# A change to a kernel

A Trainium2 kernel in Tile for eight cores. Each change is traced through the code before it is run; then its result is given, and at the end why.

## The reference

~~~python
import math
import jax, jax.numpy as jnp
from jax import lax
import numpy as np
D_MODEL = 1024
BATCH = 1
SEQ = 1024
DEPTH = 1
N_MIXERS = 2
N_CONV_LAYERS = (DEPTH + N_MIXERS - 1) // N_MIXERS
N_ATTN_LAYERS = DEPTH // N_MIXERS
CONV_KERNEL = 31
CONV_EXPAND = 2
HEAD_DIM = 128
HEADS_PER_GROUP = D_MODEL // HEAD_DIM
DILATED_GROUPS = ((128, 1), (512, 4), (2048, 16))
N_GROUPS = len(DILATED_GROUPS)
N_TOTAL_HEADS = N_GROUPS * HEADS_PER_GROUP
GROUP_WIDTH = HEADS_PER_GROUP * HEAD_DIM
QKV_WIDTH = N_GROUPS * 3 * GROUP_WIDTH
BLOCK = 128
ALIBI_MAX = 8.0
D_FF = 2816
FFN_KERNEL = 3
EPS = 1e-6
kernel_name = "hybrid_conformer_dilated_attn_convffn"
def rmsnorm(x, g):
    xf = x.astype(jnp.float32)
    y = xf * lax.rsqrt(jnp.mean(xf * xf, axis=-1, keepdims=True) + EPS)
    return (y * g.astype(jnp.float32)).astype(x.dtype)
def layernorm(x, g, b):
    xf = x.astype(jnp.float32)
    mu = jnp.mean(xf, axis=-1, keepdims=True)
    var = jnp.mean(jnp.square(xf - mu), axis=-1, keepdims=True)
    y = (xf - mu) * lax.rsqrt(var + EPS)
    return (y * g.astype(jnp.float32) + b.astype(jnp.float32)).astype(x.dtype)
def causal_dwconv(x, w, b):
    k, c = w.shape
    y = lax.conv_general_dilated(
        x, w.astype(x.dtype)[:, None, :], window_strides=(1,), padding=[(k - 1, 0)],
        dimension_numbers=("NWC", "WIO", "NWC"), feature_group_count=c)
    return y + b.astype(x.dtype)
def conformer_conv_module(h, w_in, b_in, dw, dw_b, ln_g, ln_b, w_out, b_out):
    u = h @ w_in + b_in
    a, g = jnp.split(u, 2, axis=-1)
    u = a * jax.nn.sigmoid(g)
    u = causal_dwconv(u, dw, dw_b)
    u = jax.nn.silu(layernorm(u, ln_g, ln_b))
    return u @ w_out + b_out
def dilated_branch(q, k, v, slopes, window, dilation):
    b, s, h, dh = q.shape
    n_back = window // dilation
    L = s // dilation
    nb = -(-L // BLOCK)
    Lp = nb * BLOCK
    n = b * dilation
    def to_sub(t):
        t = t.reshape(b, L, dilation, h, dh).transpose(0, 2, 1, 3, 4).reshape(n, L, h, dh)
        return jnp.pad(t, ((0, 0), (0, Lp - L), (0, 0), (0, 0)))
    def windows(t):
        t = jnp.pad(t, ((0, 0), (BLOCK, 0), (0, 0), (0, 0))).reshape(n, nb + 1, BLOCK, h, dh)
        return jnp.concatenate([t[:, :-1], t[:, 1:]], axis=2)
    qb = to_sub(q).reshape(n, nb, BLOCK, h, dh).astype(jnp.float32)
    kw = windows(to_sub(k)).astype(jnp.float32)
    vw = windows(to_sub(v)).astype(jnp.float32)
    scores = jnp.einsum("nbqhd,nbkhd->nbhqk", qb, kw) * (dh ** -0.5)
    qi = jnp.arange(BLOCK)[:, None]
    ki = jnp.arange(2 * BLOCK)[None, :]
    delta = qi + BLOCK - ki
    key_idx = jnp.arange(nb)[:, None, None] * BLOCK + ki[None] - BLOCK
    valid = (delta >= 0)[None] & (delta <= n_back)[None] & (key_idx >= 0)
    bias = -slopes.astype(jnp.float32)[:, None, None] * (delta * dilation).astype(jnp.float32)[None]
    scores = jnp.where(valid[None, :, None], scores + bias[None, None], -1e30)
    m = jnp.max(scores, axis=-1, keepdims=True)
    p = jnp.exp(scores - m)
    den = jnp.sum(p, axis=-1)
    lse = (m[..., 0] + jnp.log(den)).transpose(0, 1, 3, 2)
    o = jnp.einsum("nbhqk,nbkhd->nbqhd", p, vw) / den.transpose(0, 1, 3, 2)[..., None]
    o = o.reshape(n, Lp, h, dh)[:, :L].reshape(b, dilation, L, h, dh)
    o = o.transpose(0, 2, 1, 3, 4).reshape(b, s, h, dh)
    lse = lse.reshape(n, Lp, h)[:, :L].reshape(b, dilation, L, h)
    lse = lse.transpose(0, 2, 1, 3).reshape(b, s, h)
    return o, lse
def dilated_attention_mixer(h, w_qkv, q_norm, k_norm, w_out):
    b, s, _ = h.shape
    qkv = (h @ w_qkv).reshape(b, s, N_GROUPS, 3, HEADS_PER_GROUP, HEAD_DIM)
    slopes = jnp.asarray(
        2.0 ** (-ALIBI_MAX * (np.arange(N_TOTAL_HEADS, dtype=np.float32) + 1.0) / N_TOTAL_HEADS),
        dtype=jnp.float32).reshape(N_GROUPS, HEADS_PER_GROUP)
    qn = q_norm.reshape(N_GROUPS, HEADS_PER_GROUP, HEAD_DIM)
    kn = k_norm.reshape(N_GROUPS, HEADS_PER_GROUP, HEAD_DIM)
    outs, lses = [], []
    for g, (window, dilation) in enumerate(DILATED_GROUPS):
        q = rmsnorm(qkv[:, :, g, 0], qn[g])
        k = rmsnorm(qkv[:, :, g, 1], kn[g])
        o, lse = dilated_branch(q, k, qkv[:, :, g, 2], slopes[g], window, dilation)
        outs.append(o)
        lses.append(lse)
    wts = jax.nn.softmax(jnp.stack(lses, axis=0), axis=0)
    o = jnp.sum(wts[..., None] * jnp.stack(outs, axis=0), axis=0)
    return o.astype(h.dtype).reshape(b, s, GROUP_WIDTH) @ w_out
def conv_ffn(h, w_up, dw, dw_b, w_down):
    u = causal_dwconv(h @ w_up, dw, dw_b)
    g, v = jnp.split(u, 2, axis=-1)
    return (jax.nn.silu(g) * v) @ w_down
def setup_float32(seed: int = 0) -> dict:
    key = jax.random.key(0)
    ks = jax.random.split(key, 24)
    f32 = jnp.float32
    nrm = lambda k, shape, scale: jax.random.normal(k, shape, f32) * scale
    D, Lc, La = D_MODEL, N_CONV_LAYERS, N_ATTN_LAYERS
    return {
        "x": jax.random.normal(ks[0], (BATCH, SEQ, D), f32),
        "norm_mix": 1.0 + nrm(ks[1], (DEPTH, D), 0.02),
        "norm_ffn": 1.0 + nrm(ks[2], (DEPTH, D), 0.02),
        "cm_w_in": nrm(ks[3], (Lc, D, CONV_EXPAND * D), D ** -0.5),
        "cm_b_in": nrm(ks[4], (Lc, CONV_EXPAND * D), 0.02),
        "cm_dw": nrm(ks[5], (Lc, CONV_KERNEL, D), CONV_KERNEL ** -0.5),
        "cm_dw_b": nrm(ks[6], (Lc, D), 0.02),
        "cm_ln_g": 1.0 + nrm(ks[7], (Lc, D), 0.02),
        "cm_ln_b": nrm(ks[8], (Lc, D), 0.02),
        "cm_w_out": nrm(ks[9], (Lc, D, D), D ** -0.5),
        "cm_b_out": nrm(ks[10], (Lc, D), 0.02),
        "at_w_qkv": nrm(ks[11], (La, D, QKV_WIDTH), D ** -0.5),
        "at_q_norm": 1.0 + nrm(ks[12], (La, N_TOTAL_HEADS, HEAD_DIM), 0.02),
        "at_k_norm": 1.0 + nrm(ks[13], (La, N_TOTAL_HEADS, HEAD_DIM), 0.02),
        "at_w_out": nrm(ks[14], (La, GROUP_WIDTH, D), GROUP_WIDTH ** -0.5),
        "ff_w_up": nrm(ks[15], (DEPTH, D, 2 * D_FF), D ** -0.5),
        "ff_dw": nrm(ks[16], (DEPTH, FFN_KERNEL, 2 * D_FF), FFN_KERNEL ** -0.5),
        "ff_dw_b": nrm(ks[17], (DEPTH, 2 * D_FF), 0.02),
        "ff_w_down": nrm(ks[18], (DEPTH, D_FF, D), D_FF ** -0.5),
    }
def reference_float32(x, norm_mix, norm_ffn, cm_w_in, cm_b_in, cm_dw, cm_dw_b, cm_ln_g, cm_ln_b,
              cm_w_out, cm_b_out, at_w_qkv, at_q_norm, at_k_norm, at_w_out,
              ff_w_up, ff_dw, ff_dw_b, ff_w_down):
    for i in range(DEPTH):
        h = rmsnorm(x, norm_mix[i])
        j = i // N_MIXERS
        if i % N_MIXERS == 0:
            y = conformer_conv_module(h, cm_w_in[j], cm_b_in[j], cm_dw[j], cm_dw_b[j],
                                      cm_ln_g[j], cm_ln_b[j], cm_w_out[j], cm_b_out[j])
        else:
            y = dilated_attention_mixer(h, at_w_qkv[j], at_q_norm[j], at_k_norm[j], at_w_out[j])
        x = x + y
        x = x + conv_ffn(rmsnorm(x, norm_ffn[i]), ff_w_up[i], ff_dw[i], ff_dw_b[i], ff_w_down[i])
    return x
_drawn_inputs = setup_float32
def setup_float32(seed=0):
    import zlib
    import numpy as np
    out = dict(_drawn_inputs(seed))
    spreads = {}
    factors = {'norm_mix': 4.163,
     'norm_ffn': 4.129,
     'cm_b_in': 4.276,
     'cm_ln_g': 4.179,
     'cm_ln_b': 5.058,
     'cm_b_out': 3.004,
     'ff_dw_b': 4.381,
     'cm_dw_b': 5.21}
    for name, (base, spread) in spreads.items():
        noise = np.random.default_rng([zlib.crc32(name.encode()), seed]).standard_normal(out[name].shape)
        drawn = base * np.exp(spread * noise) if base else spread * noise
        out[name] = __import__('jax').numpy.asarray(drawn.astype(out[name].dtype))
    for name, factor in factors.items():
        out[name] = (out[name] * factor).astype(out[name].dtype)
    return out
def setup_inputs():
    return {k: jnp.asarray(v).astype(jnp.bfloat16) for k, v in setup_float32(0).items()}
def reference(**inputs):
    out = reference_float32(**{k: v.astype(jnp.float32) for k, v in inputs.items()})
    return jax.tree.map(lambda v: v.astype(jnp.bfloat16), out)
~~~

## The kernel

This version passes the check below.

~~~python
from contextlib import ExitStack
import ml_dtypes
import numpy as np
from concourse import bass, mybir
from concourse.libnrt import PhysicalAddress
from concourse.replica_groups import get_dma_mask_from_physical, logical_to_physical_core_id
BF = mybir.dt.bfloat16
F32 = mybir.dt.float32
AF = mybir.ActivationFunctionType
ALU = mybir.AluOpType
ET = mybir.EngineType
EPS = 1e-6
D = 1024
WARM = (6, 3, 3, 0, 2, 3, 2)
NB = 11
SYNC = mybir.DependencyInfo(mybir.DependencyClass.Sync, mybir.DependencyReason.DATA)
def input_shard_spec():
    return {
        "x": (None, ("core_a", "core_b"), None),
        "cm_dw": (None, None, "hbm"),
        "cm_dw_b": (None, "hbm"),
    }
def kernel(tc, ins, outs):
    nc = tc.nc
    x = ins["x"][0]
    out = outs[0][0]
    w_in = ins["cm_w_in"][0].rearrange("(k p) f -> p k f", p=128)
    w_out = ins["cm_w_out"][0].rearrange("(k p) f -> p k f", p=128)
    w_up = ins["ff_w_up"][0].rearrange("(k p) f -> p k f", p=128)
    w_down = ins["ff_w_down"][0].rearrange("(k p) f -> p k f", p=128)
    si = np.tile(np.eye(32), (4, 1))
    odd = (np.arange(128) // 32 % 2)[:, None]
    cst_np = np.concatenate([np.eye(128), si, si * (1 - odd), si * odd], axis=1).astype(ml_dtypes.bfloat16)
    cst_d = nc.inline_tensor(cst_np, name="cst")
    with ExitStack() as es:
        sb = es.enter_context(tc.sbuf_pool(name="sb", bufs=1))
        pp = es.enter_context(tc.psum_pool(name="pp", bufs=4))
        early = tc.sbuf_pool(name="early", bufs=1)
        se = early.__enter__()
        late = []
        def T(shape, dt, name):
            pool = sb
            if name in ("X2", "AA", "HF", "LN", "LZ", "Y"):
                pool = late[0]
            elif name in ("WI", "HT", "DG", "SG", "PT4", "junk", "junk2", "DWR", "DWT", "RB", "GL0", "GL1", "GL2", "GL3"):
                pool = se
            return pool.tile(shape, dt, name=name)
        def PA(dt=F32, n=512):
            return pp.tile([128, n], dt, name="pa", tag="A")
        def PB(dt=F32, n=512):
            return pp.tile([128, n], dt, name="pb", tag="B")
        U = T([128, 4, 296], BF, "U")
        UT = T([128, 8, 128], BF, "UT")
        B2 = T([128, 2, 8, 128], BF, "B2")
        HO, HP = B2[:, 0, :, :], B2[:, 1, :, :]
        HQ = T([128, 8, 260], BF, "HQ")
        HALO = T([128, 8, 2], BF, "HALO")
        A2 = T([128, NB, 128], BF, "A2")
        G = T([128, 4, 8, 256], BF, "G")
        es.enter_context(tc.manual_schedule(engines={ET.PE, ET.DVE, ET.Activation, ET.Pool, ET.SP}))
        X = T([128, 2, D], BF, "X")
        for s in range(2):
            nc.sync.dma_start(out=X[:, s, :], in_=x[s * 128:(s + 1) * 128, :])
        cst = T([128, 224], BF, "cst_sb")
        nc.scalar.dma_start(out=cst[:], in_=cst_d[:, :])
        ident, SI = cst[:, 0:128], cst[:, 128:160]
        SE = [cst[:, 160:192], cst[:, 192:224]]
        PRG = T([8, 128], BF, "PRG")
        PRB = T([12, 128], BF, "PRB")
        PR = T([112, 128], BF, "PR")
        DWR = T([128, 128], BF, "DWR")
        nc.vector.memset(DWR[:], 0.0)
        nc.vector.memset(U[:, :, 288:296], 0.0)
        nc.gpsimd.dma_start(out=PRG[:], in_=ins["norm_mix"][0].rearrange("(k p) -> k p", p=128))
        nc.gpsimd.dma_start(out=DWR[0:124, :], in_=ins["cm_dw"][0].rearrange("k (b p) -> (k b) p", p=128))
        dummy = T([128, 512], BF, "dummy")
        nc.vector.memset(dummy[:], 0.0)
        st = T([128, 8], F32, "st")
        nc.vector.memset(st[:], 1.0)
        ones = T([1, 128], BF, "ones")
        nc.vector.memset(ones[:], 1.0)
        oned = T([128, 128], BF, "oned")
        nc.vector.memset(oned[:], 1.0 / 1024)
        onef = T([128, 128], BF, "onef")
        nc.vector.memset(onef[:], 1.0)
        mhalf = T([128, 4], F32, "mhalf")
        nc.vector.memset(mhalf[:], -0.5)
        ZU = T([128, 32], BF, "ZU")
        nc.vector.memset(ZU[:], 0.0)
        HX = T([128, 8, 2], BF, "HX")
        ZH = T([128, 8, 2], BF, "ZH")
        nc.vector.memset(ZH[:], 0.0)
        tj = T([128, 2], F32, "tj")
        nc.scalar.activation(tj[:, 0:1], st[:, 0:1], AF.Sigmoid)
        h = nc.sync.partition_id() % 2
        vh = nc.vector.partition_id() % 2
        bi = ins["cm_b_in"][0]
        ROW = T([1, 1024], BF, "ROW")
        fdw = ins["ff_dw"][0]
        fdb = ins["ff_dw_b"][0]
        small = []
        for v in range(2):
            small.append((PRB[4 * v:4 * v + 4, :], bi[bass.ds(h * 512 + v * 1024, 512)].rearrange("(k p) -> k p", p=128)))
        small.append((PRB[8:12, :], ins["cm_dw_b"][0].rearrange("(k p) -> k p", p=128)))
        small.append((ROW[:, 0:1024], ins["cm_b_out"][0:1, :]))
        for i, nm in enumerate(("cm_ln_g", "cm_ln_b")):
            for o in range(2):
                hh = h if o == 0 else 1 - h
                small.append((PR[8 * i + 4 * o:8 * i + 4 * o + 4, :], ins[nm][0, bass.ds(hh * 512, 512)].rearrange("(k p) -> k p", p=128)))
        small.append((PR[16:24, :], ins["norm_ffn"][0].rearrange("(k p) -> k p", p=128)))
        for gv in range(2):
            for k in range(3):
                r0 = 24 + gv * 33 + k * 11
                small.append((PR[r0:r0 + 11, :], fdw[k, bass.ds(h * 1408 + gv * 2816, 1408)].rearrange("(b p) -> b p", p=128)))
            r0 = 90 + gv * 11
            small.append((PR[r0:r0 + 11, :], fdb[bass.ds(h * 1408 + gv * 2816, 1408)].rearrange("(b p) -> b p", p=128)))
        def small_loads(n):
            for _ in range(min(n, len(small))):
                dst, src = small.pop(0)
                nc.sync.dma_start(out=dst, in_=src)
        WI = T([128, 8, 2, 512], BF, "WI")
        for c in range(2):
            for gv in (1, 0):
                nc.sync.dma_start(out=WI[:, :, gv, c * 256:(c + 1) * 256], in_=w_in[:, :, bass.ds(h * 512 + gv * 1024 + c * 256, 256)])
                small_loads(3 if gv == 1 and c == 0 else 1)
        hist = []
        def load(dst, src, gate=None):
            i = nc.sync.dma_start(out=dst, in_=src).ins
            if len(hist) >= 2:
                tc.add_manual_dep(i, hist[-2].name, SYNC, reason="throttle")
            if gate is not None:
                tc.add_manual_dep(i, gate.name, SYNC, reason="gate")
            hist.append(i)
        WO = T([128, 8, D], BF, "WO")
        WU = T([128, 8, 2, 1408], BF, "WU")
        WD = T([128, 22, D], BF, "WD")
        wo_pieces = []
        for o in range(2):
            for j in range(2):
                hh = h if o == 0 else 1 - h
                k0 = 4 * o + 2 * j
                wo_pieces.append((WO[:, k0:k0 + 2, :], w_out[:, bass.ds(hh * 4 + 2 * j, 2), :]))
        wu_pieces = []
        for lo, n in ((0, 256), (256, 256), (512, 256), (768, 256), (1024, 384)):
            for gv in range(2):
                wu_pieces.append((WU[:, :, gv, lo:lo + n], w_up[:, :, bass.ds(h * 1408 + gv * 2816 + lo, n)]))
        wd_pieces = []
        for c in range(4):
            for o in range(2):
                hh = h if o == 0 else 1 - h
                wd_pieces.append((WD[:, o * NB:(o + 1) * NB, c * 256:(c + 1) * 256], w_down[:, bass.ds(hh * NB, NB), c * 256:(c + 1) * 256]))
        pieces = wo_pieces + wu_pieces + wd_pieces
        for p_ in pieces[:4]:
            load(*p_)
            small_loads(4)
        def warm(n, cols=512, P=PB):
            w_ = P()
            for _ in range(n):
                nc.tensor.matmul(w_[:, 0:cols], lhsT=dummy[:, 0:128], rhs=dummy[:, 0:cols], start=True, stop=True)
        with tc.collective(
            replica_groups=[list(range(8))],
            shared_outs=[U[:], UT[:], HP, HALO[:], A2[:], G[:]],
            sems=20,
        ) as cc:
            sem_i = [0]
            def next_sem():
                sem_i[0] += 1
                return cc.sems[sem_i[0] - 1]
            def send(arm, rank, dst, src, sem, eight=False):
                base = arm.logical - arm.logical % 8
                pp_ = logical_to_physical_core_id(base + rank, arm.node_id_4)
                pa = PhysicalAddress.from_phys(pp_, node_id=arm.node_id_4)
                mask = get_dma_mask_from_physical(arm.pa.phys, pp_)
                if eight:
                    bits = [e for e in range(16) if mask >> e & 1][-8:]
                    mask = sum(1 << e for e in bits)
                    assert len(bits) == 8
                else:
                    assert mask == 0xFFFF, hex(mask)
                cc.remote_dma(dst, src, remote_sem=sem, pid=pa.pnc, routing_id=pa.rid, dma_engine_mask=mask)
            def rsqrt(dst, src, n=1):
                nc.gpsimd.tensor_tensor(out=dst, in0=src, in1=mhalf[:, 0:n], op=ALU.pow)
            warm(WARM[0])
            junk = T([128, 512], BF, "junk")
            junk2 = T([128, 512], BF, "junk2")
            r1 = T([128, 4], F32, "r1")
            vv = T([128, 4], F32, "vv")
            dg = [T([128, 128], BF, f"dg{s}") for s in range(2)]
            sq = T([128, 4], F32, "sq")
            def sumsq(s):
                nc.scalar.activation(junk[:], X[:, s, 512:1024], AF.Square, scale=1 / 32.0, accum_out=sq[:, 2 * s:2 * s + 1])
                nc.vector.scalar_tensor_tensor(out=junk2[:], in0=X[:, s, 0:512], scalar=1 / 1024.0, in1=X[:, s, 0:512], op0=ALU.mult, op1=ALU.mult, accum_out=sq[:, 2 * s + 1:2 * s + 2])
            def var(s):
                nc.vector.scalar_tensor_tensor(out=vv[:, s:s + 1], in0=sq[:, 2 * s + 1:2 * s + 2], scalar=EPS, in1=sq[:, 2 * s:2 * s + 1], op0=ALU.add, op1=ALU.add)
            ptp = PB(BF, 1024)
            nc.tensor.transpose(ptp[:, 0:8], PRG[:], ident[0:8, 0:8])
            pt = [PA() for _ in range(4)]
            for s in range(2):
                sumsq(s)
                var(s)
                for k in range(8):
                    o = (k % 2) * 256 + s * 128
                    nc.tensor.matmul(pt[k // 2][:, o:o + 128], lhsT=X[:, s, k * 128:(k + 1) * 128], rhs=ident, start=True, stop=True)
            ptd = PB(BF, 1024)
            nc.tensor.transpose(ptd[:, 0:128], DWR[:], ident)
            rsqrt(r1[:, 0:2], vv[:, 0:2], 2)
            warm(WARM[6])
            PC0 = T([128, 20], F32, "PC0")
            nc.vector.tensor_copy(PC0[:, 0:8], ptp[:, 0:8])
            DWT = T([128, 128], BF, "DWT")
            HT = T([128, 8, 256], BF, "HT")
            for k in range(8):
                src = pt[k // 2][:, (k % 2) * 256:(k % 2) * 256 + 256]
                if k in (2, 3, 6, 7):
                    nc.scalar.activation(HT[:, k, :], src, AF.Copy, scale=PC0[:, k:k + 1])
                else:
                    nc.vector.tensor_scalar(HT[:, k, :], src, PC0[:, k:k + 1], None, ALU.mult)
                if k == 2:
                    nc.scalar.copy(DWT[:], ptd[:, 0:128])
                for s in range(2 if k == 1 else 0):
                    nc.vector.tensor_scalar(dg[s][:], ident, r1[:, s:s + 1], None, ALU.mult)
            XO = T([128, D], BF, "XO")
            dwt = DWT[:].rearrange("p (c e s b) -> p c s e b", c=2, e=2, s=8)
            DG = T([128, 4, 2, 8, 2, 32], BF, "DG")
            def diag(b, cs=(0, 1)):
                for c in cs:
                    nc.gpsimd.tensor_tensor(
                        out=DG[:, b, c, :, :, :],
                        in0=dwt[:, c, :, :, b].unsqueeze(3).to_broadcast([128, 8, 2, 32]),
                        in1=SI.unsqueeze(1).unsqueeze(1).to_broadcast([128, 8, 2, 32]), op=ALU.mult)
            SG = T([128, 4, 256], BF, "SG")
            PT4 = T([128, 4, 4, 264], BF, "PT4")
            CT = T([128, 2, 4, 128], BF, "CT")
            SQ = T([128, 8, 128], BF, "SQ")
            korder = (0, 2, 1, 3, 4, 6, 5, 7)
            RB = T([128, 256], BF, "RB")
            GL = [T([128, 256], BF, f"GL{i}") for i in range(4)]
            pa_ = {}
            def mm8(b, gv):
                p = PB()
                for i, k in enumerate(korder):
                    nc.tensor.matmul(p[:, 0:256], lhsT=WI[:, k, gv, b * 128:(b + 1) * 128], rhs=HT[:, k, :], start=(i == 0), stop=(i == 7))
                return p
            def gate_mm(b):
                pa_[b, 1] = mm8(b, 1)
            def gate(b):
                nc.vector.tensor_tensor(out=GL[b % 2][:], in0=pa_[b, 1][:, 0:256], in1=RB[:], op=ALU.mult)
                nc.scalar.activation(SG[:, b, :], GL[b % 2][:], AF.Sigmoid, bias=PC0[:, 12 + b:13 + b])
            def val(b):
                p = mm8(b, 0)
                nc.vector.tensor_tensor(out=GL[2 + b % 2][:], in0=p[:, 0:256], in1=RB[:], op=ALU.mult)
                return nc.vector.scalar_tensor_tensor(out=U[:, b, 32:288], in0=GL[2 + b % 2][:], scalar=PC0[:, 8 + b:9 + b], in1=SG[:, b, :], op0=ALU.add, op1=ALU.mult).ins
            def halo(b):
                sem = next_sem()
                for arm in tc.SwitchCoreId([ET.Pool], n=128):
                    r = arm.logical % 8
                    src = U[:, b, 258:288] if r < 6 else ZU[:, 0:30]
                    send(arm, (r + 2) % 8, U[:, b, 2:32], src, sem, eight=True)
                return sem
            last_cs, last_pt, last_own = [None], [None], [None]
            def conv(b, sem, P):
                cc.wait_inc(sem, 8, acquire=[U[:, b, 2:32]])
                banks = [P() for _ in range(4)]
                for s in range(8):
                    for i in range(4):
                        for c in range(2):
                            k = 16 * c + s
                            nc.tensor.matmul(
                                banks[i][64 * c:64 * c + 64, 0:264],
                                lhsT=DG[32 * i:32 * i + 32, b, c, s, :, :].rearrange("p e m -> p (e m)"),
                                rhs=U[32 * i:32 * i + 32, b, k + 2:k + 266],
                                start=(s == 0), stop=(s == 7),
                                tile_position=(32 * i, 64 * c), skip_group_check=True)
                for i in range(4):
                    if i % 2 == 0:
                        nc.scalar.copy(PT4[:, b, i, :], banks[i][:, 0:264])
                    else:
                        last_pt[0] = nc.vector.tensor_copy(PT4[:, b, i, :], banks[i][:, 0:264]).ins
            def combine(b, P):
                for s in range(2):
                    c = P()
                    for e in range(2):
                        for i in range(4):
                            t0 = s * 128 + 8 * e
                            nc.tensor.matmul(c[32 * i:32 * i + 32, 0:128], lhsT=SE[e], rhs=PT4[:, b, i, t0:t0 + 128], start=(e == 0), stop=(e == 1), tile_position=(0, 32 * i), skip_group_check=True)
                    if s == 0:
                        nc.scalar.activation(CT[:, s, b, :], c[:, 0:128], AF.Identity, bias=PC0[:, 16 + b:17 + b])
                    else:
                        last_cs[0] = nc.vector.tensor_scalar(CT[:, s, b, :], c[:, 0:128], PC0[:, 16 + b:17 + b], None, ALU.add).ins
            def exchange(lo, hi):
                sem = next_sem()
                for arm in tc.SwitchCoreId([ET.Pool], n=128):
                    r = arm.logical % 8
                    send(arm, r ^ 1, UT[:, 4 + lo:4 + hi, :], CT[:, 1 - r % 2, lo:hi, :], sem)
                return sem
            def own(lo, hi):
                last_own[0] = nc.vector.tensor_copy(UT[:, lo:hi, :], CT[:, bass.ds(vh, 1), lo:hi, :].rearrange("p s k t -> p (s k) t")).ins
                nc.scalar.activation(SQ[:, lo:hi, :], UT[:, lo:hi, :], AF.Square)
            def theirs(lo, hi):
                nc.vector.tensor_tensor(out=SQ[:, 4 + lo:4 + hi, :], in0=UT[:, 4 + lo:4 + hi, :], in1=UT[:, 4 + lo:4 + hi, :], op=ALU.mult)
            lst = []
            def moments(lo, hi):
                for k in range(lo, hi):
                    for i, src in enumerate((UT, SQ)):
                        nc.tensor.matmul(lst[1][:, i:i + 1], lhsT=src[:, k, :], rhs=oned[:, 0:1], start=(k == 0), stop=(k == 7), skip_group_check=True)
                    nc.tensor.matmul(lst[0][:, 0:128], lhsT=oned[:], rhs=UT[:, k, :], start=(k == 0), stop=(k == 7))
            diag(0)
            diag(1, (0,))
            gate_mm(0)
            prb = PA()
            for t in range(2):
                nc.tensor.matmul(prb[:, t * 128:t * 128 + 128], lhsT=onef[:], rhs=dg[t][:], start=True, stop=True)
            nc.vector.tensor_copy(RB[:], prb[:, 0:256])
            ptb = PA(BF, 1024)
            nc.tensor.transpose(ptb[:, 0:12], PRB[:], ident[0:12, 0:12])
            nc.vector.tensor_copy(PC0[:, 8:20], ptb[:, 0:12])
            gate(0)
            val(0)
            w0 = halo(0)
            gate_mm(1)
            gate(1)
            val(1)
            w1 = halo(1)
            diag(1, (1,))
            diag(2)
            gate_mm(2)
            gate(2)
            conv(0, w0, PA)
            val(2)
            w2 = halo(2)
            diag(3)
            conv(1, w1, PA)
            combine(0, PB)
            gate_mm(3)
            gate(3)
            u3 = val(3)
            nc.vector.tensor_copy(XO[:], X[:, bass.ds(vh, 1), :].rearrange("p s f -> p (s f)"))
            load(*pieces[4], gate=u3)
            nc.scalar.activation(tj[:, 1:2], st[:, 0:1], AF.Silu)
            w3 = halo(3)
            conv(2, w2, PA)
            combine(1, PB)
            s01 = exchange(0, 2)
            load(*pieces[5], gate=last_cs[0])
            ptp1 = PB(BF, 1024)
            nc.tensor.transpose(ptp1[:, 0:112], PR[:], ident[0:112, 0:112])
            PC1 = T([128, 112], F32, "PC1")
            nc.scalar.copy(PC1[:], ptp1[:, 0:112])
            conv(3, w3, PA)
            combine(2, PB)
            s2 = exchange(2, 3)
            combine(3, PB)
            s3 = exchange(3, 4)
            own(0, 2)
            own(2, 4)
            for i_, p_ in enumerate(pieces[6:11]):
                load(*p_, gate=last_own[0] if i_ == 0 else None)
            lst += [PA(), PA()]
            spans = ((0, 512), (512, 256), (768, 256))
            px = [PB() for _ in spans]
            def prelude(i):
                o, n = spans[i]
                nc.tensor.matmul(px[i][:, 0:n], lhsT=ones[:], rhs=ROW[:, o:o + n], start=True, stop=False)
                nc.tensor.matmul(px[i][:, 0:n], lhsT=ident, rhs=XO[:, o:o + n], start=False, stop=False)
            prelude(0)
            warm(WARM[0 + 1])
            moments(0, 4)
            cc.wait_inc(s01, 16, acquire=[UT[:, 4:6, :]])
            theirs(0, 2)
            moments(4, 6)
            cc.wait_inc(s2, 16, acquire=[UT[:, 6:7, :]])
            theirs(2, 3)
            moments(6, 7)
            cc.wait_inc(s3, 16, acquire=[UT[:, 7:8, :]])
            theirs(3, 4)
            early.__exit__(None, None, None)
            ft = es.enter_context(tc.sbuf_pool(name="ft", bufs=3))
            late.append(es.enter_context(tc.sbuf_pool(name="late", bufs=1)))
            moments(7, 8)
            prelude(1)
            prelude(2)
            warm(WARM[4])
            mp, qp = lst
            mb = T([128, 128], BF, "mb")
            rb = T([128, 128], BF, "rb")
            dgr = T([128, 128], BF, "dgr")
            nc.scalar.copy(mb[:], mp[:, 0:128])
            nc.vector.tensor_scalar(vv[:, 0:1], qp[:, 0:1], -1.0, None, ALU.mult)
            nc.vector.tensor_scalar(vv[:, 1:2], qp[:, 0:1], vv[:, 0:1], EPS, ALU.mult, ALU.add)
            nc.vector.tensor_scalar(vv[:, 2:3], qp[:, 1:2], vv[:, 1:2], EPS, ALU.add, ALU.max)
            rsqrt(r1[:, 2:3], vv[:, 2:3])
            LN = T([128, 8, 128], BF, "LN")
            LZ = T([128, 8, 128], BF, "LZ")
            Y = T([128, 8, 128], BF, "Y")
            nc.vector.tensor_tensor(out=LN[:], in0=UT[:], in1=mb[:].unsqueeze(1).to_broadcast([128, 8, 128]), op=ALU.subtract)
            nc.vector.tensor_scalar(dgr[:], ident, r1[:, 2:3], None, ALU.mult)
            prb = PB()
            nc.tensor.matmul(prb[:, 0:128], lhsT=onef[:], rhs=dgr[:], start=True, stop=True)
            nc.vector.tensor_copy(rb[:], prb[:, 0:128])
            warm(WARM[5], P=PA)
            for k0, k1 in ((0, 2), (2, 5), (5, 8)):
                nc.vector.tensor_tensor(out=LZ[:, k0:k1, :], in0=LN[:, k0:k1, :], in1=rb[:].unsqueeze(1).to_broadcast([128, k1 - k0, 128]), op=ALU.mult)
            for k in range(8):
                nc.scalar.activation(Y[:, k, :], LZ[:, k, :], AF.Silu, bias=PC1[:, 8 + k:9 + k], scale=PC1[:, k:k + 1])
            for k in range(8):
                for i in range(2):
                    o, n = spans[i]
                    nc.tensor.matmul(px[i][:, 0:n], lhsT=Y[:, k, :], rhs=WO[:, k, o:o + n], start=False, stop=(k == 7))
            for k in range(8):
                o, n = spans[2]
                nc.tensor.matmul(px[2][:, 0:n], lhsT=Y[:, k, :], rhs=WO[:, k, o:o + n], start=False, stop=(k == 7))
            HF = T([128, D], BF, "HF")
            jk = T([128, 512], BF, "jk")
            jk2 = T([128, 512], BF, "jk2")
            nc.scalar.activation(jk[:], px[0][:], AF.Square, scale=1 / 32.0, accum_out=st[:, 3:4])
            nc.vector.tensor_copy(HF[:, 512:768], px[1][:, 0:256])
            nc.vector.scalar_tensor_tensor(out=jk2[:, 0:256], in0=HF[:, 512:768], scalar=1 / 1024.0, in1=HF[:, 512:768], op0=ALU.mult, op1=ALU.mult, accum_out=st[:, 4:5])
            nc.scalar.activation(jk[:, 0:256], px[2][:, 0:256], AF.Square, scale=1 / 32.0, accum_out=st[:, 5:6])
            nc.vector.tensor_scalar(vv[:, 3:4], st[:, 4:5], st[:, 3:4], EPS, ALU.add, ALU.add)
            nc.vector.tensor_tensor(out=st[:, 6:7], in0=vv[:, 3:4], in1=st[:, 5:6], op=ALU.add)
            nc.vector.tensor_copy(HF[:, 0:512], px[0][:])
            rsqrt(r1[:, 3:4], st[:, 6:7])
            nc.scalar.copy(HF[:, 768:1024], px[2][:, 0:256])
            warm(WARM[2])
            dgf = T([128, 128], BF, "dgf")
            nc.vector.tensor_scalar(dgf[:], ident, r1[:, 3:4], None, ALU.mult)
            pf = [PA() for _ in range(4)]
            for k in range(8):
                nc.tensor.matmul(pf[k // 2][:, (k % 2) * 128:(k % 2 + 1) * 128], lhsT=HF[:, k * 128:(k + 1) * 128], rhs=dgf[:], start=True, stop=True)
            for k in range(8):
                src = pf[k // 2][:, (k % 2) * 128:(k % 2 + 1) * 128]
                if k // 2 % 2:
                    ho_last = nc.scalar.activation(HO[:, k, :], src, AF.Copy, scale=PC1[:, 16 + k:17 + k]).ins
                else:
                    nc.vector.tensor_scalar(HO[:, k, :], src, PC1[:, 16 + k:17 + k], None, ALU.mult)
            hx_i = nc.vector.tensor_copy(HX[:], HO[:, :, 126:128]).ins
            load(*pieces[11], gate=hx_i)
            for p_ in pieces[12:]:
                load(*p_)
            hs = [next_sem(), next_sem()]
            hx = next_sem()
            for arm in tc.SwitchCoreId([ET.Pool], n=128):
                r = arm.logical % 8
                for i in range(2):
                    send(arm, r ^ 1, HP[:, 4 * i:4 * i + 4, :], HO[:, 4 * i:4 * i + 4, :], hs[i])
                if r % 2 == 1:
                    src = ZH if r == 7 else HX
                    for s in range(2):
                        send(arm, (r + 1 + s) % 8, HALO[:], src[:], hx, eight=True)
            nc.vector.tensor_copy(HQ[:, :, 132:260], HO)
            cc.wait_inc(hs[0], 16, acquire=[HP[:, 0:4, :]])
            nc.vector.tensor_copy(HQ[:, 0:4, 2:130], HP[:, 0:4, :])
            cc.wait_inc(hs[1], 16, acquire=[HP[:, 4:8, :]])
            nc.vector.tensor_copy(HQ[:, 4:8, 2:130], HP[:, 4:8, :])
            nc.vector.tensor_copy(HQ[:, :, bass.ds(vh * 130, 2)], B2[:, bass.ds(vh, 1), :, 126:128].rearrange("p s k t -> p (s k) t"))
            cc.wait_inc(hx, 8, acquire=[HALO[:]])
            nc.vector.tensor_copy(HQ[:, :, bass.ds((1 - vh) * 130, 2)], HALO[:])
            X2 = T([128, D], F32, "X2")
            for p, (o, n) in zip(px, spans):
                nc.scalar.copy(X2[:, o:o + n], p[:, 0:n])
            AA = T([128, 2, NB, 128], BF, "AA")
            groups = ((0, 3), (3, 6), (6, 9), (9, 10), (10, 11))
            ends = {g[1] - 1: g for g in groups}
            tiles = {}
            EARLY = 6
            def group(g):
                return PA() if g % 2 == 0 else PB()
            def upmm(g, p, part):
                b, gv = g // 2, g % 2
                for k in range(8):
                    lhsT = WU[:, k, gv, b * 128:(b + 1) * 128]
                    if part == "own":
                        nc.tensor.matmul(p[:, 132:260], lhsT=lhsT, rhs=HO[:, k, :], start=(k == 0), stop=(k == 7), skip_group_check=True)
                    elif part == "rest":
                        nc.tensor.matmul(p[:, 0:132], lhsT=lhsT, rhs=HQ[:, k, 0:132], start=(k == 0), stop=(k == 7), skip_group_check=True)
                    else:
                        nc.tensor.matmul(p[:, 0:260], lhsT=lhsT, rhs=HQ[:, k, :], start=(k == 0), stop=(k == 7))
            eps_ = {}
            for g in range(EARLY):
                eps_[g] = group(g)
                upmm(g, eps_[g], "own")
            warm(WARM[3])
            for g in range(EARLY):
                upmm(g, eps_[g], "rest")
            def up(b):
                ps = []
                for gv in range(2):
                    g = 2 * b + gv
                    p = eps_[g] if g in eps_ else group(g)
                    if g >= EARLY:
                        upmm(g, p, "all")
                    ps.append(p[:, 0:260].rearrange("p (s t) -> p s t", s=2))
                w = lambda gv, kk: PC1[:, 24 + gv * 33 + kk * 11 + b:25 + gv * 33 + kk * 11 + b]
                t0 = [ft.tile([128, 2, 128], F32, name=f"t0{gv}") for gv in range(2)]
                t1 = [ft.tile([128, 2, 128], F32, name=f"t1{gv}") for gv in range(2)]
                t2 = [ft.tile([128, 2, 128], BF, name=f"t2{gv}") for gv in range(2)]
                nc.scalar.activation(t0[0][:], ps[0][:, :, 2:130], AF.Identity, bias=PC1[:, 90 + b:91 + b], scale=w(0, 2))
                if b > 0:
                    gated(b - 1)
                nc.scalar.activation(t0[1][:], ps[1][:, :, 2:130], AF.Identity, bias=PC1[:, 101 + b:102 + b], scale=w(1, 2))
                for gv in range(2):
                    nc.vector.scalar_tensor_tensor(out=t1[gv][:], in0=ps[gv][:, :, 1:129], scalar=w(gv, 1), in1=t0[gv][:], op0=ALU.mult, op1=ALU.add)
                for gv in range(2):
                    nc.vector.scalar_tensor_tensor(out=t2[gv][:], in0=ps[gv][:, :, 0:128], scalar=w(gv, 0), in1=t1[gv][:], op0=ALU.mult, op1=ALU.add)
                tiles[b] = t2
                if b > 0:
                    prod(b - 1)
            def gated(b):
                sg = ft.tile([128, 2, 128], BF, name="sgate")
                nc.scalar.activation(sg[:], tiles[b][0][:], AF.Silu)
                tiles[b] = (sg, tiles[b][1])
            def prod(b):
                sg, v_ = tiles[b]
                eng = nc.gpsimd if b < 9 else nc.vector
                eng.tensor_tensor(out=AA[:, :, b, :], in0=sg[:], in1=v_[:], op=ALU.mult)
                if b in ends:
                    lo, hi = ends[b]
                    sem = next_sem()
                    for arm in tc.SwitchCoreId([ET.Pool], n=128):
                        r = arm.logical % 8
                        send(arm, r ^ 1, A2[:, lo:hi, :], AA[:, 0, lo:hi, :], sem)
                    cc.wait_inc(sem, 16, acquire=[A2[:, lo:hi, :]])
            for b in range(NB):
                up(b)
            gated(NB - 1)
            prod(NB - 1)
            pd = {}
            def down(c, gs):
                p = pd[c] if c in pd else pd.setdefault(c, PA())
                for lo, hi in gs:
                    for own in (1, 0):
                        for b in range(lo, hi):
                            nc.tensor.matmul(p[:, 0:256], lhsT=AA[:, 1, b, :] if own else A2[:, b, :], rhs=WD[:, (0 if own else NB) + b, c * 256:(c + 1) * 256], start=(b == 0 and own == 1), stop=(b == NB - 1 and not own))
            def finish(c):
                nc.vector.tensor_tensor(out=G[:, c, 0, :], in0=pd[c][:, 0:256], in1=X2[:, c * 256:(c + 1) * 256], op=ALU.add)
                sem = next_sem()
                for arm in tc.SwitchCoreId([ET.Pool, ET.SP], n=128):
                    r = arm.logical % 8
                    if r > 0:
                        send(arm, 0, G[:, c, r, :], G[:, c, 0, :], sem, eight=True)
                    else:
                        cc.wait_inc(sem, 56, acquire=[G[:, c, 1:8, :]])
                        nc.sync.dma_start(out=out[:, c * 256:(c + 1) * 256].rearrange("(r p) d -> p r d", p=128), in_=G[:, c, :, :])
            down(0, groups[:-2])
            down(1, groups[:-2])
            down(0, groups[-2:])
            finish(0)
            down(1, groups[-2:])
            finish(1)
            for c in (2, 3):
                down(c, groups)
                finish(c)
~~~

## The check

Each version is built for the chip and then run in the instruction-level simulator with its race detector on. The run must end, and the outputs must be finite and agree with the reference within bounds. A version can fail by a data race, a semaphore race, a deadlock, NaN or inf, wrong values, a read of memory that it has not written, or a refusal by the build. The simulator fills memory that was never written with NaN and refuses most reads of bytes that still belong to an earlier tile. Tile gives a tile its slot at its first write; tiles of one tag take their slots in the order in which the code first writes them, while other ready work may be reordered; a deadlock over slots is found when the kernel is built.

## Change 1, to the kernel above

~~~diff
--- before.py
+++ after.py
@@ -11,7 +11,7 @@
 ET = mybir.EngineType
 EPS = 1e-6
 D = 1024
-WARM = (6, 3, 3, 0, 2, 3, 2)
+WARM = (5, 2, 3, 0, 2, 3, 2)
 NB = 11
 SYNC = mybir.DependencyInfo(mybir.DependencyClass.Sync, mybir.DependencyReason.DATA)
 def input_shard_spec():
@@ -40,7 +40,7 @@
         late = []
         def T(shape, dt, name):
             pool = sb
-            if name in ("X2", "AA", "HF", "LN", "LZ", "Y"):
+            if name in ("X2", "AA", "HF", "LN", "LZ", "Y", "gj"):
                 pool = late[0]
             elif name in ("WI", "HT", "DG", "SG", "PT4", "junk", "junk2", "DWR", "DWT", "RB", "GL0", "GL1", "GL2", "GL3"):
                 pool = se
@@ -231,7 +231,6 @@
             SG = T([128, 4, 256], BF, "SG")
             PT4 = T([128, 4, 4, 264], BF, "PT4")
             CT = T([128, 2, 4, 128], BF, "CT")
-            SQ = T([128, 8, 128], BF, "SQ")
             korder = (0, 2, 1, 3, 4, 6, 5, 7)
             RB = T([128, 256], BF, "RB")
             GL = [T([128, 256], BF, f"GL{i}") for i in range(4)]
@@ -295,14 +294,11 @@
                 return sem
             def own(lo, hi):
                 last_own[0] = nc.vector.tensor_copy(UT[:, lo:hi, :], CT[:, bass.ds(vh, 1), lo:hi, :].rearrange("p s k t -> p (s k) t")).ins
-                nc.scalar.activation(SQ[:, lo:hi, :], UT[:, lo:hi, :], AF.Square)
-            def theirs(lo, hi):
-                nc.vector.tensor_tensor(out=SQ[:, 4 + lo:4 + hi, :], in0=UT[:, 4 + lo:4 + hi, :], in1=UT[:, 4 + lo:4 + hi, :], op=ALU.mult)
             lst = []
             def moments(lo, hi):
                 for k in range(lo, hi):
-                    for i, src in enumerate((UT, SQ)):
-                        nc.tensor.matmul(lst[1][:, i:i + 1], lhsT=src[:, k, :], rhs=oned[:, 0:1], start=(k == 0), stop=(k == 7), skip_group_check=True)
+                    nc.tensor.matmul(lst[1][:, 0:128], lhsT=UT[:, k, :], rhs=UT[:, k, :], start=(k == 0), stop=(k == 7), skip_group_check=True)
+                    nc.tensor.matmul(lst[1][:, 128:129], lhsT=UT[:, k, :], rhs=oned[:, 0:1], start=(k == 0), stop=(k == 7), skip_group_check=True)
                     nc.tensor.matmul(lst[0][:, 0:128], lhsT=oned[:], rhs=UT[:, k, :], start=(k == 0), stop=(k == 7))
             diag(0)
             diag(1, (0,))
@@ -331,26 +327,26 @@
             diag(3)
             conv(1, w1, PA)
             combine(0, PB)
+            nc.vector.tensor_copy(XO[:], X[:, bass.ds(vh, 1), :].rearrange("p s f -> p (s f)"))
             gate_mm(3)
             gate(3)
             u3 = val(3)
-            nc.vector.tensor_copy(XO[:], X[:, bass.ds(vh, 1), :].rearrange("p s f -> p (s f)"))
             load(*pieces[4], gate=u3)
             nc.scalar.activation(tj[:, 1:2], st[:, 0:1], AF.Silu)
             w3 = halo(3)
-            conv(2, w2, PA)
             combine(1, PB)
             s01 = exchange(0, 2)
             load(*pieces[5], gate=last_cs[0])
+            conv(2, w2, PA)
+            conv(3, w3, PA)
             ptp1 = PB(BF, 1024)
             nc.tensor.transpose(ptp1[:, 0:112], PR[:], ident[0:112, 0:112])
             PC1 = T([128, 112], F32, "PC1")
-            nc.scalar.copy(PC1[:], ptp1[:, 0:112])
-            conv(3, w3, PA)
             combine(2, PB)
             s2 = exchange(2, 3)
             combine(3, PB)
             s3 = exchange(3, 4)
+            nc.scalar.copy(PC1[:], ptp1[:, 0:112])
             own(0, 2)
             own(2, 4)
             for i_, p_ in enumerate(pieces[6:11]):
@@ -366,17 +362,14 @@
             warm(WARM[0 + 1])
             moments(0, 4)
             cc.wait_inc(s01, 16, acquire=[UT[:, 4:6, :]])
-            theirs(0, 2)
             moments(4, 6)
             cc.wait_inc(s2, 16, acquire=[UT[:, 6:7, :]])
-            theirs(2, 3)
             moments(6, 7)
             cc.wait_inc(s3, 16, acquire=[UT[:, 7:8, :]])
-            theirs(3, 4)
+            moments(7, 8)
             early.__exit__(None, None, None)
             ft = es.enter_context(tc.sbuf_pool(name="ft", bufs=3))
             late.append(es.enter_context(tc.sbuf_pool(name="late", bufs=1)))
-            moments(7, 8)
             prelude(1)
             prelude(2)
             warm(WARM[4])
@@ -385,10 +378,12 @@
             rb = T([128, 128], BF, "rb")
             dgr = T([128, 128], BF, "dgr")
             nc.scalar.copy(mb[:], mp[:, 0:128])
-            nc.vector.tensor_scalar(vv[:, 0:1], qp[:, 0:1], -1.0, None, ALU.mult)
-            nc.vector.tensor_scalar(vv[:, 1:2], qp[:, 0:1], vv[:, 0:1], EPS, ALU.mult, ALU.add)
-            nc.vector.tensor_scalar(vv[:, 2:3], qp[:, 1:2], vv[:, 1:2], EPS, ALU.add, ALU.max)
-            rsqrt(r1[:, 2:3], vv[:, 2:3])
+            gj = T([128, 128], BF, "gj")
+            nc.vector.scalar_tensor_tensor(out=gj[:], in0=qp[:, 0:128], scalar=1 / 1024.0, in1=ident, op0=ALU.mult, op1=ALU.mult, accum_out=vv[:, 1:2])
+            nc.vector.tensor_scalar(vv[:, 0:1], qp[:, 128:129], -1.0, None, ALU.mult)
+            nc.vector.tensor_scalar(vv[:, 2:3], qp[:, 128:129], vv[:, 0:1], EPS, ALU.mult, ALU.add)
+            nc.vector.tensor_scalar(vv[:, 3:4], vv[:, 1:2], vv[:, 2:3], EPS, ALU.add, ALU.max)
+            rsqrt(r1[:, 2:3], vv[:, 3:4])
             LN = T([128, 8, 128], BF, "LN")
             LZ = T([128, 8, 128], BF, "LZ")
             Y = T([128, 8, 128], BF, "Y")
@@ -396,9 +391,10 @@
             nc.vector.tensor_scalar(dgr[:], ident, r1[:, 2:3], None, ALU.mult)
             prb = PB()
             nc.tensor.matmul(prb[:, 0:128], lhsT=onef[:], rhs=dgr[:], start=True, stop=True)
+            warm(WARM[5], P=PA)
+            nc.vector.tensor_tensor(out=LZ[:, 0:2, :], in0=LN[:, 0:2, :], in1=prb[:, 0:128].unsqueeze(1).to_broadcast([128, 2, 128]), op=ALU.mult)
             nc.vector.tensor_copy(rb[:], prb[:, 0:128])
-            warm(WARM[5], P=PA)
-            for k0, k1 in ((0, 2), (2, 5), (5, 8)):
+            for k0, k1 in ((2, 5), (5, 8)):
                 nc.vector.tensor_tensor(out=LZ[:, k0:k1, :], in0=LN[:, k0:k1, :], in1=rb[:].unsqueeze(1).to_broadcast([128, k1 - k0, 128]), op=ALU.mult)
             for k in range(8):
                 nc.scalar.activation(Y[:, k, :], LZ[:, k, :], AF.Silu, bias=PC1[:, 8 + k:9 + k], scale=PC1[:, k:k + 1])
@@ -464,7 +460,7 @@
             tiles = {}
             EARLY = 6
             def group(g):
-                return PA() if g % 2 == 0 else PB()
+                return PB() if g % 2 == 0 else PA()
             def upmm(g, p, part):
                 b, gv = g // 2, g % 2
                 for k in range(8):
@@ -534,19 +530,18 @@
             def finish(c):
                 nc.vector.tensor_tensor(out=G[:, c, 0, :], in0=pd[c][:, 0:256], in1=X2[:, c * 256:(c + 1) * 256], op=ALU.add)
                 sem = next_sem()
+                sem2 = next_sem() if c == 3 else sem
                 for arm in tc.SwitchCoreId([ET.Pool, ET.SP], n=128):
                     r = arm.logical % 8
                     if r > 0:
-                        send(arm, 0, G[:, c, r, :], G[:, c, 0, :], sem, eight=True)
+                        send(arm, 0, G[:, c, r, :], G[:, c, 0, :], sem if r < 4 else sem2, eight=True)
                     else:
-                        cc.wait_inc(sem, 56, acquire=[G[:, c, 1:8, :]])
-                        nc.sync.dma_start(out=out[:, c * 256:(c + 1) * 256].rearrange("(r p) d -> p r d", p=128), in_=G[:, c, :, :])
-            down(0, groups[:-2])
-            down(1, groups[:-2])
-            down(0, groups[-2:])
-            finish(0)
-            down(1, groups[-2:])
-            finish(1)
-            for c in (2, 3):
-                down(c, groups)
-                finish(c)
+                        rows = out[:, c * 256:(c + 1) * 256].rearrange("(r p) d -> p r d", p=128)
+                        if c < 3:
+                            cc.wait_inc(sem, 56, acquire=[G[:, c, 1:8, :]])
+                            nc.sync.dma_start(out=rows, in_=G[:, c, :, :])
+                        else:
+                            cc.wait_inc(sem, 24, acquire=[G[:, c, 1:4, :]])
+                            nc.sync.dma_start(out=rows[:, 0:4, :], in_=G[:, c, 0:4, :])
+                            cc.wait_inc(sem2, 32, acquire=[G[:, c, 4:8, :]])
+                            nc.sync.dma_start(out=rows[:, 4:8, :], in_=G[:, c, 4:8, :])
~~~

### Trace

1. The hunks in order.
 - `WARM[0]` goes 6→5 and `WARM[1]` 3→2: dummy matmul counts only.
 - `"gj"` is added to the names that go to `late[0]`.
 - `SQ`, its ACT write in `own`, and `theirs` are removed.
 - `moments` writes columns 0:128 and 128:129 of `lst[1]`, then `lst[0]`.
 - `XO` copy moves before `gate_mm(3)`; `combine(1)` and `exchange(0, 2)` move before `conv(2)`; the `PC1` copy moves after `exchange(3, 4)`.
 - The `theirs` calls go; `moments(7, 8)` moves before `early.__exit__`.
 - The variance comes from `gj` with `accum_out=vv[:, 1:2]`, then `vv` columns 0, 2, 3.
 - The first `LZ` piece reads `prb` in PSUM directly.
 - `group` swaps tags A and B.
 - `finish` gains `sem2` and a split store for c == 3; the lines below it, `down(...)` and `finish(...)`, are removed.

2. Warm counts. `warm(5)` and `warm(2)` write one PSUM tile each from `dummy`, which a memset fills. No reader of that tile exists. Harmless.

3. `moments` in one bank. Each PSUM tile of `PA()` is 512 fp32, one 2 KiB bank, so columns 0:128 and 128:129 share a bank and all four quadrants. By the Trainium skill's PSUM page, a first-flag matmul clears the written bits of the whole bank in the quadrants it writes, and a later matmul without the flag overwrites where the bit is clear. At k=0: the first matmul (start) writes Gram block 0 to 0:128. The second (start) clears the bits of the bank, then sets only column 128. At k=1: the first matmul has start False and finds columns 0:128 clear, so it overwrites block 0; its bits are set again. At k=2 to 7 it adds. Result: the Gram diagonal holds blocks 1 to 7, that is 7/8 of the sum of squares, while column 128 holds all eight. The earlier code had the same pattern with columns 0:1 and 1:2, but there the group that lost its k=0 term was the mean, whose square is small beside the variance, and the square sum was the later one and stayed whole. Here the losing group is the square sum. The variance falls to about 7/8, and the scale rises by about sqrt(8/7), near 7%. No error is raised; this is a finite numeric fault.

4. Variance ops. `qp[:, 0:128]` is the only PSUM tensor of `scalar_tensor_tensor`, `ident` is SBUF bf16, and `gj` is bf16 SBUF. The accumulated sum over the masked row is the diagonal entry over 1024. `vv[:, 0:1]` is minus the mean, `vv[:, 2:3]` is EPS minus mean squared, `vv[:, 3:4]` the sum of `vv[:, 1:2]` and `vv[:, 2:3]` floored at EPS (or above). `vv[:, 3:4]` is written again at the second norm, after `rsqrt` reads it; Tile orders that pair. `late` is filled before `T(..., "gj")` runs. The ops are legal.

5. Reordered attention of the conv stage. Does `combine(1)` before `conv(2)` read `PT4[:, 1]` early? `conv(1)` precedes it, so the copies exist. Does `ptp1` stall tag B? From it: ptp1, c2s0, c2s1, c3s0, c3s1; with four slots c3s1 may want ptp1's slot. Its release is the ACT copy to `PC1`, which in ACT order follows the c2s0 and c3s0 copies only; c3s1 is emptied by VectorE. ACT therefore never waits on c3s1, and no cycle forms. `PC1`'s first reader is the `Y` activation, well after.

6. `XO` copy earlier: source `X` is loaded at the start, `XO` lives in `sb`. Its readers are the preludes. `load(..., gate=u3)` is unchanged. `early.__exit__` later: `moments(7, 8)` reads `UT` and `oned`, both in `sb`, so it matters neither way.

7. `LZ[:, 0:2]` takes `LN` from SBUF and `prb` from PSUM, one PSUM tensor; `rb` is still written before pieces (2,5) and (5,8). Tag B holds three `px` and `prb`, four of four slots; `warm(WARM[5], P=PA)` uses tag A.

8. Swapped `group`. Even g now takes tag B while `px[0..2]` hold three of its slots. The `X2` copies on ACT that free them stand before the groups and depend on finished `px` matmuls and not on the groups, so group 2 and group 4 get slots. Odd g takes tag A, where `pf` is freed by the `HO` copies. No cycle found.

9. The tail. Is the hunk complete? Header `-534,19 +530,18`: the old side is ten lines of `finish` plus nine of calls; the new side counts `def`, the add, `sem`, `sem2`, `for`, `r`, `if`, `send`, `else`, `rows`, `if`, wait, store, `else`, wait, store, wait, store, which is 18. All lines are printed, and the nine calls have no successor.

10. Consequence. `finish` is the only place that names `out`: both `nc.sync.dma_start(out=rows...)` lines sit in it. `def down` and `def finish` are never called. `pd` stays empty, `G` is never written, and the last executed work is `prod(NB - 1)`. The semaphore count is 4 + 3 + 3 + 5 = 15 of 20, so that does not overflow, and the group exchanges still complete in pairs. The run can then end with every element of `out` unwritten, and never-written memory holds NaN in the simulator.

11. Could the build object first, since `G` is listed in `shared_outs` and never written? The printed lines do not decide this, and the Trainium skill does not say.

12. Weighing. The missing output store is certain on every schedule and on every core; the lost Gram block is certain too, but its values no longer reach an output. The forecast is an output full of NaN, with a builder refusal as the less likely alternative.

Verdict before the run: it produces NaN or inf (chance of passing: 3 in 100).

### Result

The version gave wrong values.

~~~text
AssertionError: relative error 1.000000e+00 > 2e-2
assert 1.0 < 0.02
~~~

## Trying a fix

Steps 9 and 10 found the missing calls of `down` and `finish`; the relative error of exactly 1.0 against 2e-2 fits an output read as zeros, not NaN. Step 3's lost Gram block lies behind it. The calls must return, and column 128:129 must stop clearing the bank.

~~~diff
--- before.py
+++ after.py
@@ -299,5 +299,5 @@
                 for k in range(lo, hi):
                     nc.tensor.matmul(lst[1][:, 0:128], lhsT=UT[:, k, :], rhs=UT[:, k, :], start=(k == 0), stop=(k == 7), skip_group_check=True)
-                    nc.tensor.matmul(lst[1][:, 128:129], lhsT=UT[:, k, :], rhs=oned[:, 0:1], start=(k == 0), stop=(k == 7), skip_group_check=True)
+                    nc.tensor.matmul(lst[1][:, 128:129], lhsT=UT[:, k, :], rhs=oned[:, 0:1], start=False, stop=(k == 7), skip_group_check=True)
                     nc.tensor.matmul(lst[0][:, 0:128], lhsT=oned[:], rhs=UT[:, k, :], start=(k == 0), stop=(k == 7))
             diag(0)
@@ -546,2 +546,11 @@
                             cc.wait_inc(sem2, 32, acquire=[G[:, c, 4:8, :]])
                             nc.sync.dma_start(out=rows[:, 4:8, :], in_=G[:, c, 4:8, :])
+            down(0, groups[:-2])
+            down(1, groups[:-2])
+            down(0, groups[-2:])
+            finish(0)
+            down(1, groups[-2:])
+            finish(1)
+            for c in (2, 3):
+                down(c, groups)
+                finish(c)
~~~

All four column blocks are computed and stored again. At k=0 the Gram matmul clears the bank, and the mean column then finds its bit clear and overwrites, so both sums keep eight blocks. Semaphores reach 15 + 5 = 20, exactly `sems=20`; the last block's counts are 24 and 32. The remaining risk is a complaint about a first write without start, or a fault in the reordered stages, which the first run partly cleared. Chance of passing: 86 in 100.

The patched version passed the check.

The run confirms that the restored calls store an output within bounds, with all 20 semaphores taken; the patched version was not run on a chip. The patch cures both faults and gives up nothing of change 1. The `start=False` hunk was not tested alone, so its share is not proven. A third `PA()` tile for the mean column would be another place to mend the second fault.

## Why change 1 failed

A function that is defined and never called emits no instruction; the code itself decides this. Before the change, the nine lines below `finish`, eight calls and one `for`, made its store run for each `c`. That the unwritten output buffer held zeros is likely, not stated by the message. On a chip no instruction would write the output either; what its buffer would hold was not run.

The second fault rests on the rule of the Trainium skill's PSUM page that step 3 names.

The trace in hindsight. Step 10 found the cause but ended falsely: "never-written memory holds NaN in the simulator" was applied to `out` without asking whether an external output buffer counts as that memory. The result shows the buffer finite. Step 12 and the verdict carried that error on into the forecast of NaN. Step 11 left open whether the build would refuse a `G` that is never written; the run reached the comparison, so it did not.

The line counts of step 9 and the semaphore count of step 10 hold. Two small counts do not: the "nine calls" of step 9 are nine lines with eight calls, and the stores that step 10 calls "both" are three lines.

Step 3's second fault is real by the skill's PSUM page, but no run showed it by itself: the first run stored no output, and the patched version mended both faults at once.

To carry over. When a hunk rewrites a helper at the end of a kernel, check that its calls survive below it and that some executed line still stores the output. Forecast an unwritten output separately from unwritten on-chip memory, since here it came back finite.
